# A change to a kernel

A Trainium2 kernel in raw Bass. Each change is traced through the code before it is run; then its result is given, and at the end why.

## The inputs

From the reference program:

~~~python
D_MODEL = 1024
BATCH = 1
SEQ = 256
DEPTH = 2
CHUNK = 64
N_MIXERS = 2
HEAD_SIZE = 64
N_HEADS = D_MODEL // HEAD_SIZE
D_FF = 4 * D_MODEL
CONV_WIDTH = 3
D_DECAY_LORA = 64
D_AAA_LORA = 64
D_MV_LORA = 32
D_GATE_LORA = 160
N_CONV_LAYERS = (DEPTH + 1) // 2
N_RWKV_LAYERS = DEPTH // 2
N_VRES = max(N_RWKV_LAYERS - 1, 0)
N_MOD = 6
NORM_EPS = 1e-6
GN_EPS = 64e-5
Q_BLOCK = 128
HEAD_DIM = 64
A_HEADS = D_MODEL // HEAD_DIM
A_KV_HEADS = 4
IDX_HEADS = 8
IDX_DIM = 64
TOPK_MAX = 256
B_HEADS = D_MODEL // HEAD_DIM
D_FF_2 = 4 * D_MODEL
ROPE_THETA = 10000.0
EPS = 1e-6
N_A = DEPTH // 2
N_B = DEPTH - N_A
A_Q = A_HEADS * HEAD_DIM
A_KV = A_KV_HEADS * HEAD_DIM
A_QI = IDX_HEADS * IDX_DIM
A_IN = A_Q + 2 * A_KV + A_QI + IDX_DIM + IDX_HEADS
A_SPLITS = [A_Q, A_Q + A_KV, A_Q + 2 * A_KV, A_Q + 2 * A_KV + A_QI, A_Q + 2 * A_KV + A_QI + IDX_DIM]
B_QK = B_HEADS * HEAD_DIM
B_KV_IN = 2 * B_QK + B_HEADS
_drawn_inputs = setup_inputs
def setup_inputs(seed=0):
    out = dict(first_inputs(seed))
    for name, value in second_inputs(seed + 1).items():
        if name != "x":
            out[name + "_2"] = value
    return out
def setup_inputs(seed=0):
    import zlib
    import numpy as np
    out = dict(_drawn_inputs(seed))
    spreads = {}
    factors = {'rw_w1': 6.603,
     'rw_w2': 5.769,
     'rw_a0': 2.797,
     'rw_a1': 3.127,
     'rw_a2': 2.884,
     'rw_ln_w': 2.964,
     'rw_ln_b': 4.306,
     'g_kv_2': 29.45,
     'g_attn_b_2': 28.976,
     'g_mlp_2': 4.816,
     'g_final_2': 30.468}
    for name, (base, spread) in spreads.items():
        noise = np.random.default_rng([zlib.crc32(name.encode()), seed]).standard_normal(out[name].shape)
        drawn = base * np.exp(spread * noise) if base else spread * noise
        out[name] = __import__('jax').numpy.asarray(drawn.astype(out[name].dtype))
    for name, factor in factors.items():
        out[name] = (out[name] * factor).astype(out[name].dtype)
    return out
~~~

## The kernel

This version passes the check below. Parts that the changes do not touch are left out, as marked.

~~~python
from contextlib import ExitStack
import concourse.bass as bass
import numpy as np
from concourse import mybir
ALU = mybir.AluOpType
ACT = mybir.ActivationFunctionType
F32 = mybir.dt.float32
F32R = mybir.dt.float32r
AX_X = mybir.AxisListType.X
P = 128
SEQ = 256
D = 1024
KT = D // P
QT = SEQ // P
FF = 4 * D
GROUPS = FF // D
# ... lines 17 to 21 left out
UC = 256
UPD = D // UC
# ... lines 24 to 26 left out
RD, RA, RG = 64, 64, 160
# ... lines 28 to 32 left out
VEC_ADA_B, VEC_NORM_G, VEC_CONV_W, VEC_MU = 0, 96, 128, 152
VEC_W0, VEC_A0, VEC_KK, VEC_KA, VEC_RK, VEC_LNW, VEC_LNB = 200, 208, 216, 224, 232, 240, 248
VEC_C, VEC_FINAL, VEC_GA, VEC_GKV, VEC_GB, VEC_GMLP, VEC_GFIN = 256, 264, 272, 280, 288, 296, 312
N_VEC = 320
# ... lines 37 to 41 left out
CONST_COLS, CONST_AT = {}, [0]
# ... lines 43 to 82 left out
def build(nc, A, out):
    with ExitStack() as ctx:
        sems = {}
        def sem(name):
            if name not in sems:
                sems[name] = ctx.enter_context(nc.semaphore(name))
            return sems[name]
# ... lines 90 to 95 left out
        def at(name, shape, off, dt=F32):
            return nc.alloc_sbuf_tensor_at(name, shape, dt, offset=off)
        def new(name, shape, dt=F32):
            return at(name, shape, here(4 * int(np.prod(shape[1:]))), dt)
        FM = [P, KT, SEQ]
        FMB = 4 * KT * SEQ
        NSTAGE = 4
# ... lines 103 to 106 left out
        act_off = [here(FMB) for _ in range(4)]
        h_hi, h_lo, z_hi, z_lo = (at(n, FM, o, F32R) for n, o in zip(("h_hi", "h_lo", "z_hi", "z_lo"), act_off))
        tmp_off = top[0]
        tmp = new("tmp", FM)
        sq = new("sq", FM)
        r_off = [here(FMB) for _ in range(6)]
        scr_off = here(26 * 1024)
        part_cols = [CONST_AT[i + 1] - CONST_AT[i] for i in range(3)]
        const_off = [here(4 * part_cols[0])]
        const_off += [here(4 * max(part_cols[1:]))] * 2
        const = [at(f"const{i}", [P, n], o) for i, (n, o) in enumerate(zip(part_cols, const_off))]
        vecT = new("vecT", [P, N_VEC])
        mods = [new(f"mod{i}", [P, 48]) for i in range(2)]
# ... lines 120 to 125 stand in the diff
            return const[i][:, lo - CONST_AT[i]:hi - CONST_AT[i]]
        ident, mean_w, ones_w, head_ones, head_mean, rot_w = (c_(n) for n in ("ident", "mean", "ones", "head_ones", "head_mean", "rot"))
        level_t = c_("level_t").rearrange("p (j q) -> p j q", j=6)
        admit, causal = c_("admit"), c_("causal")
        PACK = P + SEQ
        KEYS = (P, SEQ)
# ... lines 132 to 141 stand in the diff
        PADT = SEQ + 2
        u_pad = at("u_pad", [P, KT, PADT], scr_off)
# ... lines 144 to 146 left out
        RW = [at(f"rw{i}", FM, r_off[i]) for i in range(6)]
# ... lines 148 to 154 left out
        lora_in_w, lora_in_a, lora_in_g = rw_c, rw_a, rw_v
# ... lines 156 to 210 left out
        acc = [ctx.enter_context(nc.psum_tensor(f"acc{i}", [P, 2, SEQ], F32)) for i in range(4)]
        un = [ctx.enter_context(nc.psum_tensor(f"un{i}", [P, 2, SEQ], F32)) for i in range(2)]
        stat_ps = ctx.enter_context(nc.psum_tensor("stat_ps", [P, 2, SEQ], F32))
        misc = ctx.enter_context(nc.psum_tensor("misc", [P, 2, SEQ], F32))
# ... lines 215 to 230 left out
        def cols(w, c0, n=UC, r0=0):
            return [(0, n, w[r0:r0 + D, c0:c0 + n].rearrange("(t p) n -> p t n", p=P))]
# ... lines 233 to 249 left out
        U_CONV_IN = add_dense(A["conv_w_in"][0], 3 * D)
        U_CONV_OUT = add_dense(A["conv_w_out"][0], D)
        U_MLP = [add_mlp(A["mlp_w1"][0], A["mlp_w2"][0])]
# ... lines 253 to 277 left out
        NU = len(units)
# ... lines 279 to 294 left out
        N_CONV, N_MLP0, N_RW, N_MLP1, N_FIN1, N_A, N_MLP2, N_B, N_MLP3, N_OUT = range(10)
        N_MLP = [N_MLP0, N_MLP1, N_MLP2, N_MLP3]
        H_BASE = {N_CONV: 0, N_MLP0: 8, N_MLP1: 16, N_A: 24, N_MLP2: 32, N_B: 40, "B_q": 48, N_MLP3: 56}
        H_ODD_ON_POOL = [H_BASE[n] for n in (N_A, N_MLP2, N_B, N_MLP3)]
        ROPE_USE = (0, 1, 2, 3, 5, 6, 7, 8)
        ROPE_KI, ROPE_QI, ROPE_K, ROPE_Q, N_ROPE = 0, 1, 3, 4, 8
        const_in, const_b_in, x_loaded, vec_loaded, lora_loaded, bf_loaded = (sem(n) for n in ("const_in", "const_b_in", "x_loaded", "vec_loaded", "lora_loaded", "bf_loaded"))
        landed = [sem(f"unit_landed{i}") for i in range(NSTAGE)]
        hi_made, lo_made, unit_done, un_free = (sem(n) for n in ("hi_made", "lo_made", "unit_done", "un_free"))
# ... lines 304 to 319 stand in the diff
            wkv_prepare += [("t1", j, 0), ("t1", j, 1), ("dx", j, 0), ("dx", j, 1)]
        WKV_CHAIN_AFTER = (0, 1, 2, 4, 6, 8, 10, 12, 14, 16, 18, 20)
        wkv_chain = [(step, c, c // 2) for c in range(CHUNKS) for step in ("rhs", "u", "sy")]
        WKV_STEPS = []
        for n, step in enumerate(wkv_prepare):
# ... lines 325 to 332 left out
        def wkv_steps(p):
            for step, j, h in WKV_STEPS:
                chain_step = step in ("rhs", "u", "sy")
# ... lines 336 to 358 stand in the diff
                    sp.dma_start(lora1[:, :, RD:RD + RA], A["rw_a1"][0].rearrange("(t p) n -> p t n", p=P)).then_inc(lora_loaded, 16)
                    sp.dma_start(lora1[:, :, RD + RA:], A["rw_g1"][0].rearrange("(t p) n -> p t n", p=P)).then_inc(lora_loaded, 16)
                    sp.dma_start(lora_w2[0:RD, :], A["rw_w2"][0]).then_inc(lora_loaded, 16)
                    sp.dma_start(lora_w2[RD:RD + RA, :], A["rw_a2"][0]).then_inc(lora_loaded, 16)
                    sp.dma_start(lora_g2a[:, :], A["rw_g2"][0, 0:P, :]).then_inc(lora_loaded, 16)
                    sp.dma_start(lora_g2b[:, :], A["rw_g2"][0, P:RG, :]).then_inc(lora_loaded, 16)
                if u == U_MLP[1] + UPD:
                    sp.wait_ge(sem("x_ready"), 8 * N_MLP1 + 8)
                    sp.dma_start(const[2][:], A["const_table"][:, CONST_AT[2]:]).then_inc(const_b_in, 16)
# ... lines 368 to 379 stand in the diff
            sp.dma_start(out_v, out_tok[:]).then_inc(sem("stored"), 16)
            sp.wait_ge(sem("stored"), 16)
        tp_done, x_ready = sem("tp_done"), sem("x_ready")
        sq_ready, stat_done, log_done, ms_ready, root_ready = (sem(n) for n in ("sq_ready", "stat_done", "log_done", "ms_ready", "root_ready"))
# ... lines 384 to 400 left out
        f_abs, f_exp, f_one, f_log, f_ready, f_bcast, cumk_ready, cumq_ready = (
# ... lines 402 to 411 stand in the diff
            chain = sem("pool_chain")
            count = [0]
            def link(ins):
# ... lines 415 to 454 stand in the diff
            for m in (b_bd, k_bd, v_bd, ar[0], ar[1]):
                ins = G.memset(m[:], 0.0)
# ... lines 457 to 474 left out
            def build_ar(p):
# ... lines 476 to 485 left out
                G.tensor_tensor(m[:, :, P:P + CHUNK], in_chunks(rw_r, p, 0, P), wc, ALU.mult).then_inc(sem("built"), 1)
            def gate_products(p):
                spread = lambda vec: vecT[:, vec + p:vec + p + 1].to_broadcast([P, SEQ])
                link(G.tensor_tensor(rw_c[:, p, :], rw_r[:, p, :], rw_k[:, p, :], ALU.mult))
                G.tensor_tensor(rw_c[:, p, :], rw_c[:, p, :], spread(VEC_RK), ALU.mult).then_inc(rk_ready, 1)
                if p == 0:
                    pool.wait_ge(lora2_out, 20)
# ... lines 493 to 498 stand in the diff
                        pool.wait_ge(sem("inv_ready"), 12 * p + 2)
                    else:
                        pool.wait_ge(sem("t1_done"), 10 * p + 2 * (j - 2))
                    G.tensor_tensor(n_m[(j - 1) % 2][:], n_t[:], level_t[:, j, :].unsqueeze(1).to_broadcast([P, CHUNKS, P]), ALU.mult)\
# ... lines 503 to 509 left out
            for step, j in GROUP_POOL:
                if step == "weigh":
                    pool.wait_ge(yc_ready, j + 1)
                    t = slice(*GN_GROUPS[j])
                    G.tensor_tensor(rw_k[:, t, :], y_wkv[:, t, :], rw_k[:, t, :], ALU.mult).then_inc(weighed, 1)
                elif step == "gate":
                    pool.wait_ge(bonus_shifted, j + 1)
                    t = slice(2 * j, 2 * j + 2)
                    G.tensor_tensor(rw_v[:, t, :], rw_v[:, t, :], g_wkv[:, t, :], ALU.mult).then_inc(bonus_gated, 1)
                else:
# ... lines 520 to 522 left out
                    G.tensor_tensor(rw_k[:, t, :], rw_k[:, t, :], rw_v[:, t, :], ALU.add).then_inc(group_done, 1)
            def odd_lows(n):
                for k in range(1, KT, 2):
                    pool.wait_ge(h_hi_made, H_BASE[n] + k + 1)
                    G.tensor_tensor(h_lo[:, k, :], tmp[:, k, :], h_hi[:, k, :].bitcast(F32), ALU.subtract).then_inc(h_odd_made, 1)
# ... lines 528 to 551 left out
        def _(act):
# ... lines 553 to 563 left out
            def split(u):
                split_half(u, 0)
                split_half(u, 1)
            chain = sem("act_chain")
            count = [0]
            def link(ins):
                count[0] += 1
                ins.then_inc(chain, 1)
                act.wait_ge(chain, count[0])
# ... lines 573 to 588 left out
            def norm_stats(n):
                for t in range(KT):
                    square(n, t)
                norm_root(n)
            def norm_root(n):
                act.wait_ge(stat_done, n + 1)
                A_(rstd[:, 1, :], stat_ps[:, 0, :], ACT.Ln, bias=eps_norm).then_inc(log_done, 1)
                act.wait_ge(log_done, n + 1)
                A_(rstd[:, 2, :], rstd[:, 1, :], ACT.Exp, scale=-0.5).then_inc(root_ready, 1)
            def norm_split(base, hi, shift):
                for t in range(KT):
                    act.wait_ge(normed, base + t + 1)
                    if shift is None:
                        A_(hi[:, t, :], tmp[:, t, :], ACT.Copy).then_inc(h_hi_made, 1)
                    else:
                        A_(hi[:, t, :], tmp[:, t, :], ACT.Identity, bias=shift[:, t:t + 1]).then_inc(h_hi_made, 1)
            def z_split(zc, j):
                act.wait_ge(zf_ready, zf_count(zc))
                A_(z_hi[:, 2 * j:2 * j + 2, :], zf[zc % 2][:], ACT.Copy).then_inc(z_hi_made, 1)
            def evac(u, v, dst, scale=1.0):
                act.wait_ge(unit_done, u + 1)
                A_(dst, un[v % 2][:], ACT.Copy, scale=scale).then_inc(un_free, 1)
            def mlp(m, n_next):
                u, v, zc = U_MLP[m], V_MLP[m], Z_MLP[m]
                for g in range(GROUPS):
                    for j in range(UPD):
# ... lines 615 to 617 left out
                        if j < UPD - 1:
                            split(uu + 2)
                            z_split(zc + UPD * g + j, j)
                        else:
# ... lines 622 to 639 stand in the diff
                    evac(U_CONV_IN + j, V_CONV + j, dst)
# ... lines 641 to 647 stand in the diff
            def mix_split(m):
                act.wait_ge(mix_ready, m + 1)
                A_(mix_dst[m // KT][:, m % KT, :], mixf[:, m % 4, :], ACT.Copy).then_inc(mix_hi, 1)
            for t in range(KT + 2):
                if t < KT:
                    act.wait_ge(hs_normed, t + 1)
                    A_(tmp[:, t, :], tmp[:, t, :], ACT.Identity, bias=mods[1][:, t:t + 1]).then_inc(hs_shifted, 1)
# ... lines 655 to 658 left out
            def wkv_build(p):
# ... lines 660 to 669 left out
                A_(v_bd[HD:P, :, CHUNK:P], v[HD:P], ACT.Copy).then_inc(v_built, 1)
            def lora1_outs(n):
# ... lines 672 to 674 left out
                if n == 0:
                    A_(lora_h[0:RD, 0, :], acc[0][0:RD, 0, :], ACT.Tanh).then_inc(lora1_out, 1)
                elif n == 1:
                    A_(lora_h[RD:RD + RA, 1, :], acc[1][RD:RD + RA, 0, :], ACT.Copy).then_inc(lora1_out, 1)
                else:
                    A_(lora_h[:, 2, :], acc[2][:, 0, :], ACT.Sigmoid).then_inc(lora1_out, 1)
                    A_(lora_h[0:RG - P, 3, :], acc[3][0:RG - P, 0, :], ACT.Sigmoid).then_inc(lora1_out, 1)
            def lora2_outs(which):
                dst, vec = ((rw_a, VEC_A0), (rw_c, VEC_W0))[which]
                for t in range(KT):
                    if t % 2 == 0:
                        act.wait_ge(lora2_done, 4 * which + t // 2 + 1)
                    A_(dst[:, t, :], acc[t // 2][:, t % 2, :], ACT.Sigmoid, bias=vecT[:, vec + t:vec + t + 1]).then_inc(lora2_out, 1)
            for j in range(12):
                dst = (rw_k, rw_r, rw_v)[j // 4]
# ... lines 690 to 863 left out
        def _(dve):
# ... lines 865 to 867 left out
            def link(ins):
                count[0] += 1
                ins.then_inc(chain, 1)
                dve.wait_ge(chain, count[0])
# ... lines 872 to 879 left out
            def split(u):
                split_half(u, 0)
                split_half(u, 1)
            def norm_stats(n):
                dve.wait_ge(log_done, n + 1)
                V.tensor_scalar(rstd[:, 0, :], stat_ps[:, 0, :], NORM_EPS, -0.5, ALU.add, ALU.mult).then_inc(ms_ready, 1)
                dve.wait_ge(root_ready, n + 1)
                dve.wait_ge(ms_ready, n + 1)
                link(V.tensor_tensor(rstd[:, 1, :], rstd[:, 0, :], rstd[:, 2, :], ALU.mult))
                link(V.tensor_tensor(rstd[:, 1, :], rstd[:, 1, :], rstd[:, 2, :], ALU.mult))
                link(V.scalar_tensor_tensor(out=rstd[:, 2, :], in0=rstd[:, 1, :], scalar=1.5, in1=rstd[:, 2, :], op0=ALU.add, op1=ALU.mult))
# ... lines 891 to 893 left out
            def norm_split(base, g, shift, hi, lo):
                for t in range(KT + 2):
                    if t < KT:
                        if base == H_BASE["B_q"] and t % 2:
                            dve.wait_ge(h_odd_made, KT // 2 * H_ODD_ON_POOL.index(H_BASE[N_B]) + t // 2 + 1)
                        norm_mul(tmp, t, g).then_inc(normed, 1)
                    if t >= 2 and base in H_ODD_ON_POOL:
                        if t % 2 == 0:
                            k = t - 2
                            dve.wait_ge(h_hi_made, base + k + 1)
                            V.tensor_tensor(lo[:, k, :], tmp[:, k, :], hi[:, k, :].bitcast(F32), ALU.subtract).then_inc(h_lo_made, 2)
                    elif t >= 2:
                        k = t - 2
                        dve.wait_ge(h_hi_made, base + k + 1)
                        if shift is None:
                            ins = V.tensor_tensor(lo[:, k, :], tmp[:, k, :], hi[:, k, :].bitcast(F32), ALU.subtract)
                        else:
                            ins = V.scalar_tensor_tensor(out=lo[:, k, :], in0=tmp[:, k, :], scalar=shift[:, k:k + 1],
                                                         in1=hi[:, k, :].bitcast(F32), op0=ALU.add, op1=ALU.subtract)
                        ins.then_inc(h_lo_made, 1)
# ... lines 914 to 933 left out
            def mlp(m, gate):
                u, v, zc = U_MLP[m], V_MLP[m], Z_MLP[m]
                for g in range(GROUPS):
                    for j in range(UPD):
                        uu = u + 2 * UPD * g + j
                        k = zc + UPD * g + j
                        dve.wait_ge(relu_ready, 4 * GROUPS * m + UPD * g + j + 1)
# ... lines 941 to 944 left out
                        if j < UPD - 1:
                            split(uu + 2)
                            z_split(k, j)
                        else:
# ... lines 949 to 961 stand in the diff
            V.tensor_copy(vecT[:], flat(un[0])[:, 0:N_VEC]).then_inc(un_free, 1)
# ... lines 963 to 965 left out
            dve.wait_ge(silu_e, 1)
# ... lines 967 to 1014 stand in the diff
                if j < 8:
                    split(U_CONV_IN + j + 2)
                else:
                    k = j - 8
                    t0 = 2 * k
                    dve.wait_ge(unit_done, U_CONV_IN + j + 1)
# ... lines 1021 to 1030 left out
                                                         op0=ALU.mult, op1=ALU.add)
                        link(ins)
# ... lines 1033 to 1050 stand in the diff
                c = VEC_MU + 8 * which + t
                return V.scalar_tensor_tensor(out=dst, in0=sq[:, t, :], scalar=vecT[:, c:c + 1], in1=tmp[:, t, :], op0=ALU.mult, op1=ALU.add)
            mix_dst = ((h_hi, h_lo), (z_hi, z_lo), (h_hi, h_lo))
# ... lines 1054 to 1058 left out
            def mix_low(m):
                hi, lo = mix_dst[m // KT]
                if m == KT:
# ... lines 1062 to 1068 stand in the diff
                if 1 <= t <= KT:
                    k = t - 1
# ... lines 1071 to 1075 left out
            def mixes(m0, m1):
                for m in range(m0, m1 + 2):
                    if m < m1:
# ... lines 1079 to 1085 stand in the diff
                if j == 4:
                    dve.wait_ge(unit_done, U_RWK + 4)
                    mixes(2 * KT, 3 * KT)
                split(U_RWK + j + 2)
# ... lines 1090 to 1096 left out
                if j == 6:
                    for k in range(4):
                        dve.wait_ge(ss_done, k + 1)
                        V.tensor_scalar(tmp[:, 2 * k:2 * k + 2, :], acc[k][:], 1e-24, None, ALU.max).then_inc(ss_ready, 1)
# ... lines 1101 to 1105 left out
                if j == 8:
                    link(V.scalar_tensor_tensor(out=tmp[:], in0=tmp[:], scalar=-3.0, in1=sq[:], op0=ALU.add, op1=ALU.mult))
# ... lines 1108 to 1113 stand in the diff
                    for t in range(KT):
                        ins = V.tensor_scalar(tmp[:, t, :], rw_a[:, t, :], -1.0, vecT[:, VEC_KA + t:VEC_KA + t + 1], ALU.add, ALU.mult)
# ... lines 1116 to 1138 left out
            for slot in range(PAIRS + 1):
                for n, (step, p, j, h) in enumerate(wkv_steps(slot)):
                    half, half2 = slice(2 * h, 2 * h + 2), slice(2 * P * h, 2 * P * (h + 1))
                    xt = inv_t[p % 2]
                    if step == "gram":
# ... lines 1144 to 1146 left out
                        V.tensor_tensor(n_t[:, half, :], raw_n, bc4(c_("before"), 2), ALU.mult)
                        V.tensor_tensor(n_m[0][:, half, :], raw_n, bc4(level_t[:, 1, :], 2), ALU.mult)
                        link(V.tensor_tensor(lrb_t[p % 2][:, half, :], acc[h][:, :, P:P + CHUNK], bc4(c_("upto"), 2), ALU.mult))
                        V.tensor_tensor(xt[:, half, :], xt[:, half, :], bc4(ident, 2), ALU.add).then_inc(inv_ready, 1)
                    elif step == "tok":
                        raw_k = acc[2 + h]
                        V.tensor_tensor(lak_t[p % 2][:, half, :], raw_k[:, :, 0:P], bc4(c_("before"), 2), ALU.mult)
# ... lines 1154 to 1241 left out
            def scores(qt):
                dst = score[:, QUERY[qt]]
# ... lines 1244 to 1318 left out
            for t in range(KT):
                norm_mul(tmp, t, vecT[:, VEC_GFIN:VEC_GFIN + KT]).then_inc(normed, 1)
# ... lines 1321 to 1325 left out
        def _(pe):
            MM = nc.tensor.matmul
# ... lines 1328 to 1351 left out
            def sum_squares(n, t):
                pe.wait_ge(sq_ready, 8 * n + t + 1)
                if t == 0 and n:
                    pe.wait_ge(ms_ready, n)
                    pe.wait_ge(root_ready, n)
                ins = MM(stat_ps[:, 0, :], mean_w, sq[:, t, :], start=(t == 0), stop=(t == KT - 1))
                if t == KT - 1:
                    ins.then_inc(stat_done, 1)
            def norm_stats(n):
                for t in range(KT):
                    sum_squares(n, t)
            def keep_warm(v, n):
                free_bank(v)
                for _ in range(n):
                    MM(flat(un[v % 2]), ident, const[0][:, 0:2 * SEQ], start=True, stop=True)
# ... lines 1367 to 1372 stand in the diff
                sum_squares(n, KT - 2)
                sum_squares(n, KT - 1)
            def h_ready(base):
                def ready(kt):
                    if kt % 2 and base in H_ODD_ON_POOL:
                        pe.wait_ge(h_odd_made, KT // 2 * H_ODD_ON_POOL.index(base) + kt // 2 + 1)
                    else:
                        pe.wait_ge(h_lo_made, base + kt + 1)
# ... lines 1381 to 1401 stand in the diff
                ins = nc.tensor.transpose(flat0[:, P * i:P * i + n], vec_in[0:n, i, :], ident[0:n, 0:n])
            ins.then_inc(tp_done, 1)
            pe.wait_ge(x_loaded, 16)
            for j in range(4):
# ... lines 1406 to 1408 left out
                    pe.wait_ge(x_ready, 2 * (j - 1))
                for m in range(2):
# ... lines 1411 to 1446 stand in the diff
                pe.wait_ge(lora_mixed, n + 1)
                c0 = (0, RD, RD + RA)[n]
                outs = ((acc[0][0:RD, 0, :], c0, RD),), ((acc[1][RD:RD + RA, 0, :], c0, RA),), ((acc[2][:, 0, :], c0, P), (acc[3][0:RG - P, 0, :], c0 + P, RG - P))
# ... lines 1450 to 1466 left out
            for j in range(12):
                free_bank(V_RKV + j)
                unit(U_RWK + j, un[(V_RKV + j) % 2], ((h_hi, h_lo), (z_hi, z_lo), (h_hi, h_lo))[j // 4],
# ... lines 1470 to 1472 left out
                if 7 <= j <= 8:
# ... lines 1474 to 1479 stand in the diff
                            ins = MM(acc[k][:, m, :], head_ones, tmp[:, 2 * k + m, :], start=True, stop=True)
# ... lines 1481 to 1591 left out
            def attention(kind, k_of, v_of):
                b = HEADS * kind
                for i in range(-3, HEADS + 1):
# ... lines 1595 to 1604 left out
                    if 0 <= i < HEADS:
# ... lines 1606 to 1609 left out
                        dst = flat((stat_ps, misc)[i % 2])
# ... lines 1611 to 1732 left out
~~~

## The check

Each version is built for the chip and then run in the instruction-level simulator with its race detector on. The run must end, and the outputs must be finite and agree with the reference within bounds. A version can fail by a data race, a semaphore race, a deadlock, NaN or inf, wrong values, a read of memory that it has not written, or a refusal by the build. The simulator fills memory that was never written with NaN and refuses most reads of bytes that still belong to an earlier tile. The race detector takes semaphore waits and drains, with what follows from them, as order. Queue order serves between TensorE's matmuls and transposes, except in the row-tile case below; on another engine it does not order a compute instruction's write after an earlier compute instruction's read, whatever the distance. It also counts as data races, when nothing orders them, two engines on one PSUM bank and 32-partition quadrant, reads included; two matmuls from different row tiles of one tiling mode into one bank and quadrant; and two Pool instructions in which different Q7 cores both read or both write the same 16 partitions, the cores being counted from each operand's start partition. A wait on an engine's compute instruction covers its earlier compute instructions. Most reads of SBUF or PSUM bytes last written under another tensor's name are refused, padding included.

## Change 1, to the kernel above

~~~diff
--- before.py
+++ after.py
@@ -120,6 +120,7 @@
         gain = new("gain", [P, 4, KT])
         small = new("small", [P, 64])
         rstd = new("rstd", [P, 3, SEQ])
+        c_rep = new("c_rep", [P, KT, 32])
         def c_(name):
             lo, hi = CONST_COLS[name]
             i = max(i for i in range(3) if CONST_AT[i] <= lo)
@@ -132,10 +133,9 @@
         QUERY = (slice(0, P), slice(P, PACK))
         x_in = at("x_in", [P, QT, D], scr_off)
         vec_in = at("vec_in", [P, 3, P], scr_off + 8192)
-        ada_acc = at("ada_acc", [P, 6 * D], r_off[0])
-        ada_first = [at(f"ada_first{i}", [P, KT, UC], o) for i, o in enumerate(act_off + [tmp_off] + r_off[3:6])]
-        ada_dve = ada_first[6]
-        ada_pool = [ada_first[5], ada_first[7]]
+        ada_off = act_off + [tmp_off] + r_off[0:5]
+        ada_buf = [at(f"ada_buf{i}", [P, 2, D], o) for i, o in enumerate(ada_off)]
+        ada_row = [at(f"ada_row{i}", [P, 2 * P], r_off[5] + 1024 * i) for i in range(2)]
         c_silu = small[:, 0:8]
         eps_norm, eps_group = small[:, 32:33], small[:, 33:34]
         b_gate = at("b_gate", FM, scr_off + 16 * 1024)
@@ -304,16 +304,28 @@
         VEC_DMAS = 2
         def freed(v):
             return v + 1 if v < V_X else v - 3
-        N_ADA = 6 * D // UC
+        ADA_SETS = 12
+        ADA_PIECES = 4
+        N_ADA = ADA_SETS * ADA_PIECES
         ADA_FIRST = 8
-        ADA_PE = (2, 7)
-        ADA_ORDER = (2, 0, 1, 3, 4, 7, 5, 6)
-        ADA_DVE = (1, 3, 5) + tuple(range(9, 20, 2)) + tuple(range(N_ADA + 2, 2 * N_ADA, 3))
-        ADA_POOL = tuple(a for a in range(2 * N_ADA) if a not in ADA_DVE + ADA_PE)
-        def ada_cols(a):
-            return cols(A["ada_w"][a // N_ADA], a % N_ADA * UC)[0][2]
-        def ada_count(units_of, a_end):
-            return sum(a < a_end for a in units_of)
+        ADA_ONCE, ADA_RING = 5, 5
+        def ada_slot(k):
+            return k if k < ADA_ONCE else ADA_ONCE + (k - ADA_ONCE) % ADA_RING
+        def ada_landing(k):
+            return (k - ADA_FIRST) // ADA_RING + 1
+        def ada_src(k):
+            s, q = k // ADA_PIECES, k % ADA_PIECES
+            w = A["ada_w"][s // 6]
+            return w[2 * P * q:2 * P * (q + 1), D * (s % 6):D * (s % 6 + 1)].rearrange("(t p) n -> p t n", p=P)
+        def ada_after(slot):
+            return ADA_FIRST + slot if ADA_FIRST + slot < N_ADA else None
+        def ada_set_copied_at(slot):
+            return slot // 4 + 2 if slot % 4 == 3 and slot // 4 + 2 < ADA_SETS else None
+        def ada_set_turned_at(slot):
+            return ada_set_copied_at(slot - 1) if slot else None
+        def ada_set_added_at(slot):
+            return ada_set_copied_at(slot - 2) if slot > 1 else None
+        S_CONV, S_OUT, S_MLP = 0, 12, 16
         WKV_LEVELS = range(1, 6)
         wkv_prepare = [("gram", 0, 0), ("gram", 0, 1), ("tok", 0, 0), ("tok", 0, 1), ("x1", 0, 0), ("x1", 0, 1)]
         for j in WKV_LEVELS:
@@ -336,23 +348,28 @@
                 if 0 <= p - chain_step < PAIRS:
                     yield step, p - chain_step, j, h
         block = ctx.enter_context(nc.Block())
+        ada_first_landed = [sem(f"ada_first_landed{i}") for i in range(ADA_FIRST)]
+        ada_landed = [sem(f"ada_landed{i}") for i in range(ADA_RING)]
+        ada_used, ada_copied, ada_turned, ada_added = (sem(n) for n in ("ada_used", "ada_copied", "ada_turned", "ada_added"))
+        const_mid_in = sem("const_mid_in")
         @block.sync
         def _(sp):
             sp.dma_start(vec_in[:, 0:2, :], A["vec_table"][0:2 * P].rearrange("(t r) q -> r t q", r=P)).then_inc(vec_loaded, 16)
             sp.dma_start(vec_in[0:N_VEC - 2 * P, 2, :], A["vec_table"][2 * P:]).then_inc(vec_loaded, 16)
-            for i in range(2):
-                sp.dma_start(const[i][:], A["const_table"][:, CONST_AT[i]:CONST_AT[i + 1]]).then_inc(const_in, 16)
+            sp.dma_start(const[0][:], A["const_table"][:, CONST_AT[0]:CONST_AT[1]]).then_inc(const_in, 16)
             sp.dma_start(x_in[:], A["x"][0].rearrange("(a p) d -> p a d", p=P)).then_inc(x_loaded, 16)
-            for a in range(ADA_FIRST):
-                sp.dma_start(ada_first[a][:], ada_cols(a)).then_inc(sem(f"ada_first_landed{a}"), 16)
-            ada_at = [U_CONV_IN + NSTAGE] + [U_CONV_IN + 2 * k + 8 for k in range(5)] + [U_MLP[0] + 1] +\
-                [U_MLP[0] + 8 * g + d + 7 for g in range(GROUPS) for d in (UPD, UPD + 2)][:-1]
             def load_unit(u):
                 if u >= NSTAGE:
                     sp.wait_ge(lo_made, 2 * (u - NSTAGE + 1))
                 for lo, hi, src in units[u]:
                     sp.dma_start(stage[u % NSTAGE][:, :, lo:hi], src).then_inc(landed[u % NSTAGE], 32 // len(units[u]))
-            for u in range(NU):
+            for k in range(ADA_FIRST):
+                if k == ADA_FIRST - 1:
+                    load_unit(0)
+                sp.dma_start(ada_buf[ada_slot(k)][:], ada_src(k)).then_inc(ada_first_landed[k], 16)
+            for u in range(1, NU):
+                if u == U_MLP[0] + 8:
+                    sp.dma_start(const[1][:], A["const_table"][:, CONST_AT[1]:CONST_AT[2]]).then_inc(sem("const_mid_in"), 16)
                 if u == U_RWK + NSTAGE:
                     sp.wait_ge(sem("x_ready"), 8 * N_RW + 8)
                     sp.dma_start(lora1[:, :, 0:RD], A["rw_w1"][0].rearrange("(t p) n -> p t n", p=P)).then_inc(lora_loaded, 16)
@@ -368,12 +385,6 @@
                 if u == U_F:
                     sp.wait_ge(sem("x_ready"), 8 * N_MLP2 + 8)
                     sp.dma_start(b_f[:], A["b_f_2"].rearrange("(h a) -> h a", a=1)).then_inc(bf_loaded, 16)
-                if u in ada_at:
-                    k = ada_at.index(u) + ada_count(ADA_DVE, ADA_FIRST)
-                    if u == ada_at[0]:
-                        sp.wait_ge(sem("ada_summed_pe"), 1)
-                    sp.wait_ge(sem("ada_dve_done"), k)
-                    sp.dma_start(ada_dve[:], ada_cols(ADA_DVE[k])).then_inc(sem("ada_dve_landed"), 16)
                 load_unit(u)
             out_v = out[0].rearrange("(a p) d -> p a d", p=P)
             sp.wait_ge(un_free, freed(V_OUT + 3))
@@ -402,10 +413,7 @@
             sem(n) for n in ("f_abs", "f_exp", "f_one", "f_log", "f_ready", "f_bcast", "cumk_ready", "cumq_ready"))
         qk_done, max_ready, exp_done, sum_ready, p0_ready, p1_ready, pt_done, pt_out, pv_done = (
             sem(n) for n in ("qk_done", "max_ready", "exp_done", "sum_ready", "p0_ready", "p1_ready", "pt_done", "pt_out", "pv_done"))
-        silu_e, silu_ready, ada_summed_pe = sem("silu_e"), sem("silu_ready"), sem("ada_summed_pe")
-        ada_first_landed = [sem(f"ada_first_landed{a}") for a in range(ADA_FIRST)]
-        ada_pool_landed = [sem(f"ada_pool_landed{i}") for i in range(2)]
-        ada_dve_landed, ada_dve_done, ada_pool_done, ada_summed = (sem(n) for n in ("ada_dve_landed", "ada_dve_done", "ada_pool_done", "ada_summed"))
+        silu_e, silu_ready, rep_ready = sem("silu_e"), sem("silu_ready"), sem("rep_ready")
         @block.gpsimd
         def _(pool):
             G = nc.gpsimd
@@ -415,40 +423,18 @@
                 count[0] += 1
                 ins.then_inc(chain, 1)
                 pool.wait_ge(chain, count[0])
-            n_first = ada_count(ADA_POOL, ADA_FIRST)
-            def load_ada(k):
-                pool.dma_start(ada_pool[k % 2][:], ada_cols(ADA_POOL[k])).then_inc(ada_pool_landed[k % 2], 16)
-            pool.wait_ge(sem("silu_ready"), 1)
-            for k, a in enumerate(ADA_POOL):
-                if k < n_first:
-                    pool.wait_ge(ada_first_landed[a], 16)
-                    w = ada_first[a]
-                else:
-                    if a >= N_ADA > ADA_POOL[k - 1]:
-                        pool.wait_ge(ada_summed, 4)
-                    pool.wait_ge(ada_pool_landed[k % 2], 16 * ((k - n_first) // 2 + 1))
-                    w = ada_pool[k % 2]
-                link(G.tensor_tensor(w[:], w[:], c_silu.unsqueeze(2).to_broadcast([P, KT, UC]), ALU.mult))
-                link(G.tensor_tensor(w[:, 0:4, :], w[:, 0:4, :], w[:, 4:8, :], ALU.add))
-                link(G.tensor_tensor(w[:, 0:2, :], w[:, 0:2, :], w[:, 2:4, :], ALU.add))
-                G.tensor_tensor(ada_acc[:, a % N_ADA * UC:(a % N_ADA + 1) * UC], w[:, 0, :], w[:, 1, :], ALU.add).then_inc(ada_pool_done, 1)
-                if k == n_first - 1:
-                    pool.wait_ge(ada_pool_done, n_first)
-                    pool.wait_ge(ada_dve_done, ada_count(ADA_DVE, ADA_FIRST))
-                    pool.wait_ge(ada_summed_pe, 1)
-                    load_ada(n_first)
-                    load_ada(n_first + 1)
-                elif n_first <= k and k + 2 < len(ADA_POOL):
-                    pool.wait_ge(ada_pool_done, k + 1)
-                    load_ada(k + 2)
+            for k in range(ADA_FIRST, N_ADA):
+                if k == ADA_FIRST:
+                    pool.wait_ge(ada_first_landed[k - 1], 16)
+                if k >= ADA_ONCE + ADA_RING:
+                    pool.wait_ge(ada_used, k - ADA_RING + 1)
+                pool.dma_start(ada_buf[ada_slot(k)][:], ada_src(k)).then_inc(ada_landed[ada_slot(k) - ADA_ONCE], 16)
             for m in range(KT):
                 pool.wait_ge(mix_hi, m + 1)
                 G.tensor_tensor(h_lo[:, m, :], mixf[:, m % 4, :], h_hi[:, m, :].bitcast(F32), ALU.subtract).then_inc(mix_lo, 1)
             pool.wait_ge(sem("xx_ready"), KT)
             for dst, which in ((lora_in_w, 1), (lora_in_a, 4), (lora_in_g, 5)):
                 mu = vecT[:, VEC_MU + 8 * which:VEC_MU + 8 * which + 8].unsqueeze(2).to_broadcast([P, KT, SEQ])
-                if dst is lora_in_g:
-                    pool.wait_ge(sem("ada_summed_pe"), 6)
                 link(G.tensor_tensor(dst[:], sq[:], mu, ALU.mult))
                 G.tensor_tensor(dst[:], dst[:], tmp[:], ALU.add).then_inc(sem("lora_mixed"), 1)
             pool.wait_ge(sem("lora2_done"), 8)
@@ -493,6 +479,7 @@
                 G.tensor_tensor(rw_k[:, p, :], g_wkv[:, p, :], spread(VEC_LNW), ALU.mult).then_inc(sem("gate_weighed"), 1)
             build_bk(0)
             build_ar(0)
+            pool.wait_ge(const_mid_in, 16)
             for p in range(PAIRS):
                 for j in WKV_LEVELS[1:]:
                     if j == 2:
@@ -622,18 +609,31 @@
                             split_half(uu + 2, 0)
                             z_split(zc + UPD * g + j, j)
                             split_half(uu + 2, 1)
+                            if m == 0:
+                                copy_set(ada_set_copied_at(S_MLP + 2 * UPD * g + j))
                     if g < GROUPS - 1:
                         for j in range(UPD):
                             split(u + 2 * UPD * g + UPD + j + 2)
+                        if m == 0:
+                            copy_set(ada_set_copied_at(S_MLP + 2 * UPD * g + 2 * UPD - 1))
                     else:
                         last_splits(u + 2 * UPD * g + UPD, n_next)
+            def copy_set(s):
+                if s is None:
+                    return
+                act.wait_ge(ada_used, ADA_PIECES * (s + 1))
+                if s >= 2:
+                    act.wait_ge(ada_turned, s - 1)
+                A_(ada_row[s % 2][:], misc[:, s % 2, :], ACT.Copy).then_inc(ada_copied, 1)
             load_tables(6)
             act.wait_ge(un_free, freed(V_VEC))
             A_(small[:, 8:16], vecT[:, VEC_C:VEC_C + KT], ACT.Exp, scale=-1.0).then_inc(silu_e, 1)
             norm_stats(N_CONV)
+            copy_set(0)
             split(0)
+            copy_set(1)
+            norm_split(H_BASE[N_CONV], h_hi, mods[0][:, 0:8])
             split(1)
-            norm_split(H_BASE[N_CONV], h_hi, mods[0][:, 0:8])
             for j in range(12):
                 if j < 8:
                     dst = (b_gate if j < 4 else tmp)[:, 2 * (j % 4):2 * (j % 4) + 2, :]
@@ -641,7 +641,9 @@
                 split(U_CONV_IN + j + 2)
                 if j >= 8:
                     z_split(Z_CONV + j - 8, j - 8)
+                copy_set(ada_set_copied_at(S_CONV + j))
             last_splits(U_CONV_OUT, N_MLP0)
+            copy_set(ada_set_copied_at(S_OUT + UPD - 1))
             norm_split(H_BASE[N_MLP0], h_hi, mods[0][:, 24:32])
             mlp(0, N_RW)
             mix_dst = (h_hi, z_hi, h_hi)
@@ -949,13 +951,15 @@
                             split_half(uu + 2, 0)
                             z_split(k, j)
                             split_half(uu + 2, 1)
+                        if m == 0:
+                            add_set(ada_set_added_at(S_MLP + 2 * UPD * g + j))
                     for j in range(UPD):
                         if g < GROUPS - 1:
                             split(u + 2 * UPD * g + UPD + j + 2)
                         else:
                             last_residuals(u + 2 * UPD * g + UPD, gate, j)
-                        if m == 0 and j in (0, 2):
-                            ada()
+                        if m == 0:
+                            add_set(ada_set_added_at(S_MLP + 2 * UPD * g + UPD + j))
             V.memset(eps_norm, NORM_EPS)
             V.memset(eps_group, GN_EPS)
             dve.wait_ge(tp_done, 1)
@@ -967,48 +971,32 @@
             link(V.tensor_scalar(small[:, 16:24], small[:, 8:16], 1.0, None, ALU.add))
             link(V.reciprocal(small[:, 24:32], small[:, 16:24]))
             V.tensor_tensor(c_silu, vecT[:, VEC_C:VEC_C + KT], small[:, 24:32], ALU.mult).then_inc(silu_ready, 1)
+            dve.wait_ge(silu_ready, 1)
+            V.tensor_copy(c_rep[:], c_silu.unsqueeze(2).to_broadcast([P, KT, 32])).then_inc(rep_ready, 1)
             for j in range(2, 4):
                 dve.wait_ge(tp_done, 2 + j)
                 V.tensor_copy(x[:, 2 * j:2 * j + 2, :], un[(V_X + j) % 2][:]).then_inc(x_ready, 2)
-            dve.wait_ge(silu_ready, 1)
-            ada_done = [0]
-            def ada():
-                k = ada_done[0]
-                ada_done[0] += 1
-                a = ADA_DVE[k]
-                if a < ADA_FIRST:
-                    dve.wait_ge(ada_first_landed[a], 16)
-                    w = ada_first[a]
-                else:
-                    dve.wait_ge(ada_dve_landed, 16 * (k + 1 - ada_count(ADA_DVE, ADA_FIRST)))
-                    w = ada_dve
-                    if a >= N_ADA > ADA_DVE[k - 1]:
-                        dve.wait_ge(ada_summed, 4)
-                dst = ada_acc[:, a % N_ADA * UC:(a % N_ADA + 1) * UC]
-                link(V.tensor_scalar(dst, w[:, 0, :], c_silu[:, 0:1], None, ALU.mult))
-                for t in range(1, KT):
-                    ins = V.scalar_tensor_tensor(out=dst, in0=w[:, t, :], scalar=c_silu[:, t:t + 1], in1=dst, op0=ALU.mult, op1=ALU.add)
-                    if t < KT - 1:
-                        link(ins)
-                ins.then_inc(ada_dve_done, 1)
-            def mod_out(layer, c0, c1, k):
-                dve.wait_ge(ada_summed_pe, k)
-                V.tensor_tensor(mods[layer][:, c0:c1], misc[:, 0, c0:c1], vecT[:, VEC_ADA_B + 48 * layer + c0:VEC_ADA_B + 48 * layer + c1],
-                                ALU.add).then_inc(ada_summed, 1)
-                dve.wait_ge(ada_summed, k)
+            def add_set(s):
+                if s is None:
+                    return
+                dve.wait_ge(ada_turned, s + 1)
+                by_block = lambda m: m.rearrange("p (j b) -> p j b", b=2)
+                turned = stat_ps[:, s % 2, :].rearrange("p (b j r) -> p j b r", b=2, r=32)[:, :, :, 0]
+                c0 = 8 * (s % 6)
+                V.tensor_tensor(by_block(mods[s // 6][:, c0:c0 + 8]), turned, by_block(vecT[:, VEC_ADA_B + 8 * s:VEC_ADA_B + 8 * s + 8]),
+                                ALU.add).then_inc(ada_added, 1)
+                dve.wait_ge(ada_added, s + 1)
             def mod_gain(layer, sub):
                 link(V.scalar_tensor_tensor(out=gain[:, 2 * layer + sub, :], in0=mods[layer][:, 24 * sub + 8:24 * sub + 16], scalar=1.0,
                                             in1=vecT[:, VEC_NORM_G + 8 * (2 * layer + sub):VEC_NORM_G + 8 * (2 * layer + sub) + 8],
                                             op0=ALU.add, op1=ALU.mult))
-            ada()
             norm_stats(N_CONV)
-            for _ in range(1, ada_count(ADA_DVE, ADA_FIRST)):
-                ada()
             split(0)
-            split(1)
-            mod_out(0, 0, 16, 1)
+            add_set(0)
+            add_set(1)
             mod_gain(0, 0)
             norm_split(H_BASE[N_CONV], gain[:, 0, :], mods[0][:, 0:8], h_hi, h_lo)
+            split(1)
             link(V.memset(u_pad[:, :, 0:2], 0.0))
             conv_w = [vecT[:, VEC_CONV_W + 8 * k:VEC_CONV_W + 8 * k + 8] for k in range(3)]
             for j in range(12):
@@ -1033,18 +1021,14 @@
                     V.tensor_tensor(zf[(Z_CONV + k) % 2][:], conv_y[:], b_gate[:, t0:t0 + 2, :], ALU.mult).then_inc(zf_ready, 1)
                     split(U_CONV_IN + j + 2)
                     z_split(Z_CONV + k, k)
-                if j % 2:
-                    ada()
-            mod_out(0, 16, 24, 2)
+                add_set(ada_set_added_at(S_CONV + j))
             for j in range(UPD):
                 last_residuals(U_CONV_OUT, mods[0][:, 16:24], j)
+                add_set(ada_set_added_at(S_OUT + j))
             norm_stats(N_MLP0)
-            mod_out(0, 24, 40, 3)
             mod_gain(0, 1)
             norm_split(H_BASE[N_MLP0], gain[:, 1, :], mods[0][:, 24:32], h_hi, h_lo)
-            mod_out(0, 40, 48, 4)
             mlp(0, mods[0][:, 40:48])
-            mod_out(1, 0, 24, 5)
             mod_gain(1, 0)
             norm_stats(N_RW)
             def mix(dst, t, which):
@@ -1062,7 +1046,6 @@
                     dve.wait_ge(mix_lo, KT)
                 dve.wait_ge(mix_hi, m + 1)
                 V.tensor_tensor(lo[:, m % KT, :], mixf[:, m % 4, :], hi[:, m % KT, :].bitcast(F32), ALU.subtract).then_inc(mix_lo, 1)
-            dve.wait_ge(ada_pool_done, len(ADA_POOL))
             for t in range(KT + 1):
                 if t < KT:
                     norm_mul(tmp, t, gain[:, 2, :]).then_inc(hs_normed, 1)
@@ -1079,7 +1062,6 @@
                         mix_in(m)
                     if m - 2 >= m0:
                         mix_low(m - 2)
-            mod_out(1, 24, 48, 6)
             mod_gain(1, 1)
             mixes(KT, 2 * KT)
             for j in range(12):
@@ -1108,6 +1090,7 @@
                     link(V.scalar_tensor_tensor(out=rw_kk[:], in0=rw_kk[:], scalar=0.5, in1=tmp[:], op0=ALU.mult, op1=ALU.mult))
                 if j == 9:
                     dve.wait_ge(lora2_out, 16)
+                    dve.wait_ge(const_mid_in, 16)
                     for t in range(KT):
                         ins = V.tensor_tensor_scan(rw_c[:, t, :], c_("resets"), rw_c[:, t, :], 0.0, ALU.mult, ALU.add)
                     ins.then_inc(cum_ready, 1)
@@ -1367,6 +1350,8 @@
             def last_units(u, n, ready, first=True):
                 for j in range(UPD):
                     unit(u + j, acc[j], (z_hi, z_lo), ready if j == 0 else None, first=first)
+                    if u == U_CONV_OUT:
+                        ada_piece(S_OUT + j)
                     if j:
                         sum_squares(n, 2 * j - 2)
                         sum_squares(n, 2 * j - 1)
@@ -1381,21 +1366,53 @@
                 return ready
             def z_ready(zc):
                 return lambda kt: pe.wait_ge(z_lo_made, zc + kt // 2 + 1) if kt % 2 == 0 else None
+            def ada_products(k):
+                s, q = k // ADA_PIECES, k % ADA_PIECES
+                if k < ADA_FIRST:
+                    pe.wait_ge(ada_first_landed[k], 16)
+                else:
+                    pe.wait_ge(ada_landed[ada_slot(k) - ADA_ONCE], 16 * ada_landing(k))
+                if k == 0:
+                    pe.wait_ge(rep_ready, 1)
+                if q == 0 and s >= 2:
+                    pe.wait_ge(ada_copied, s - 1)
+                for t in range(2):
+                    for j in range(4):
+                        ins = MM(misc[32 * j:32 * j + 32, s % 2, :], c_rep[:, 2 * q + t, :], ada_buf[ada_slot(k)][:, t, 2 * P * j:2 * P * (j + 1)],
+                                 start=(q == 0 and t == 0), stop=(q == ADA_PIECES - 1 and t == 1), skip_group_check=True)
+                ins.then_inc(ada_used, 1)
+            def turn_set(s):
+                pe.wait_ge(ada_copied, s + 1)
+                if s == 0:
+                    pe.wait_ge(ms_ready, 1)
+                    pe.wait_ge(root_ready, 1)
+                if s >= 2:
+                    pe.wait_ge(ada_added, s - 1)
+                for b in range(2):
+                    ins = nc.tensor.transpose(stat_ps[:, s % 2, P * b:P * b + P], ada_row[s % 2][:, P * b:P * b + P], ident)
+                ins.then_inc(ada_turned, 1)
+            def ada_piece(slot):
+                if ada_after(slot) is not None:
+                    ada_products(ada_after(slot))
+                if ada_set_turned_at(slot) is not None:
+                    turn_set(ada_set_turned_at(slot))
             def mlp(m, n, n_next):
                 u, v, zc = U_MLP[m], V_MLP[m], Z_MLP[m]
                 for g in range(GROUPS):
                     for j in range(UPD):
                         free_bank(v + UPD * g + j)
                         unit(u + 2 * UPD * g + j, un[(v + j) % 2], (h_hi, h_lo), h_ready(H_BASE[n]) if g == 0 and j == 0 else None)
+                        if m == 0:
+                            ada_piece(S_MLP + 2 * UPD * g + j)
                     if g == GROUPS - 1:
-                        if m == 0:
-                            ada_sum(0, 24, 5)
                         last_units(u + 2 * UPD * g + UPD, n_next, z_ready(zc + UPD * g), first=False)
                         continue
                     for j in range(UPD):
                         unit(u + 2 * UPD * g + UPD + j, acc[j], (z_hi, z_lo), z_ready(zc + UPD * g) if j == 0 else None,
                              first=(g == 0), last=False)
-            pe.wait_ge(const_in, 32)
+                        if m == 0:
+                            ada_piece(S_MLP + 2 * UPD * g + UPD + j)
+            pe.wait_ge(const_in, 16)
             pe.wait_ge(vec_loaded, 16 * VEC_DMAS)
             flat0 = flat(un[0])
             for i, n in enumerate((P, P, N_VEC - 2 * P)):
@@ -1411,36 +1428,16 @@
                     for a in range(QT):
                         ins = nc.tensor.transpose(un[(V_X + j) % 2][:, m, P * a:P * a + P], x_in[:, a, P * (2 * j + m):P * (2 * j + m) + P], ident)
                 ins.then_inc(tp_done, 1)
-            def ada_sum(c0, c1, k):
-                if k > 1:
-                    pe.wait_ge(ada_summed, k - 1)
-                per = UC // P
-                for c in (range(c0, c1) if k > 1 else [per * a + m for a in ADA_ORDER for m in range(per)]):
-                    a = (N_ADA if k >= 5 else 0) + c * P // UC
-                    if a in ADA_PE:
-                        pe.wait_ge(silu_ready, 1)
-                        pe.wait_ge(ada_first_landed[a], 16)
-                        for t in range(KT):
-                            ins = MM(misc[:, 0, c:c + 1], ada_first[a][:, t, c * P % UC:c * P % UC + P], c_silu[:, t:t + 1],
-                                     start=(t == 0), stop=(t == KT - 1))
-                        continue
-                    if c * P % UC == 0:
-                        a_end = a + 1
-                        pe.wait_ge(ada_dve_done, ada_count(ADA_DVE, a_end))
-                        pe.wait_ge(ada_pool_done, ada_count(ADA_POOL, a_end))
-                    ins = MM(misc[:, 0, c:c + 1], ada_acc[:, P * c:P * c + P], ones_w[:, 0:1], start=True, stop=True)
-                ins.then_inc(ada_summed_pe, 1)
-            norm_stats(N_CONV)
-            ada_sum(0, 16, 1)
+            for k in range(ADA_FIRST):
+                ada_products(k)
+            turn_set(0)
+            turn_set(1)
             for j in range(12):
                 free_bank(V_CONV + j)
                 unit(U_CONV_IN + j, un[(V_CONV + j) % 2], (h_hi, h_lo), h_ready(H_BASE[N_CONV]) if j == 0 else None)
-            ada_sum(16, 24, 2)
+                ada_piece(S_CONV + j)
             last_units(U_CONV_OUT, N_MLP0, z_ready(Z_CONV))
-            ada_sum(24, 40, 3)
-            ada_sum(40, 48, 4)
             mlp(0, N_MLP0, N_RW)
-            ada_sum(24, 48, 6)
             def lora1_products(n):
                 if n == 0:
                     pe.wait_ge(lora_loaded, 16 * 7)
@@ -1474,6 +1471,7 @@
                     lora2_products(j - 7)
                 if j == 6:
                     pe.wait_ge(lora1_out, 4)
+                    pe.wait_ge(const_mid_in, 16)
                     for k in range(4):
                         pe.wait_ge(kksq_ready, k + 1)
                         for m in range(2):
~~~

### Trace

1. The hunks in order.
- Allocations: adds `c_rep` (1 KiB per partition). Replaces `ada_acc` and `ada_first` by ten `ada_buf` over act_off, tmp_off and r_off[0:5], plus two `ada_row` in r_off[5].
- Schedule helpers: 12 sets of 4 pieces, ring slots 5 to 9.
- Semaphores and SP: per-piece `ada_first_landed`, `const_mid_in`, and const[1] loaded later. The old ada loads go.
- Pool: multiplies replaced by ada DMAs for k = 8 to 47. `const_mid_in` wait before the pair loop.
- ACT: `copy_set` reads `misc` and writes `ada_row`. The order of split(1) and norm_split changes.
- DVE: `c_rep`, and `add_set` reading `stat_ps`. `ada` and `mod_out` go.
- PE: `ada_products`, `turn_set` and `ada_piece` added. `ada_sum` goes, and so does the call `norm_stats(N_CONV)`. The const wait becomes 16, with `const_mid_in` waits added.

2. Sizes. `ada_buf` is 2 * 1024 * 4 = 8192 bytes, equal to FMB = 4 * 8 * 256 = 8192. `ada_row` is 256 * 4 = 1024 bytes at spacing 1024. Both fit. The only growth is the 1 KiB of `c_rep`; the full total cannot be formed from the printed lines.

3. Operand legality of the new products. Stationary `c_rep[:, 2*q+t, :]` is [128, 32] and moving is [128, 256]. The output is `misc[32*j:32*j+32, s%2, :]`, starting at 0, 32, 64 or 96. The Trainium skill's TensorE page allows exactly these output starts as column tiles. All four products use K = 128, so there is no second row tile. The operands are F32 in SBUF and the output is fp32 in PSUM. Legal.

4. Does a start flag destroy another set? `misc` is [P, 2, 256] fp32, one 2 KiB bank. Set 1 starts at k = 4 with `start=(q == 0 and t == 0)`, clearing the bits of the whole bank in each quadrant. The Trainium skill's PSUM page says only bits are cleared, not data. Set 0 made its last product at k = 3, so its half keeps its numbers. Within a set, the four j go to different quadrants. This closes.

5. Landing and reuse. k = 0 to 7 land in slots 0 to 7, each with its own semaphore. Pool issues k = 8 and 9 to slots 8 and 9 (r_off[3], r_off[4]) without a wait on use; nothing earlier occupies them. k = 10 goes to 5 + 5 % 5 = slot 5 after `ada_used` >= 6, so piece 5 was consumed. k = 12 goes to slot 7 after 8. k = 13 goes to slot 8 after 9, where piece 8 was. The last, k = 47, goes to slot 7 after 43, where piece 42 was. `ada_landing(47)` = 39 // 5 + 1 = 8, and slot 7 receives k = 12, 17, ..., 47, which is eight landings. The counts agree.

6. `c_rep` before its first read: DVE writes `c_silu`, waits `silu_ready` 1, copies and increments `rep_ready`. PE does `pe.wait_ge(rep_ready, 1)` at k = 0. Closed.

7. PE start-up. After the x transposes, PE runs `ada_products(0)` to `(7)`, needing only landed loads and `rep_ready`. `ada_used` reaches 8. Then `turn_set(0)` runs `pe.wait_ge(ada_copied, 1)`, followed by `pe.wait_ge(ms_ready, 1)` and `pe.wait_ge(root_ready, 1)`. Who makes these?

8. `ada_copied` comes from ACT `copy_set(0)`, which stands after `norm_stats(N_CONV)` in ACT order. That call squares eight tiles, then `norm_root(0)` does `act.wait_ge(stat_done, n + 1)`, that is stat_done >= 1. `ms_ready` comes from DVE `norm_stats(0)` after `dve.wait_ge(log_done, 1)`, and log_done comes from the same ACT `norm_root(0)` after stat_done. Everything rests on stat_done = 1.

9. Who increments `stat_done`? The printed increment is in PE `sum_squares`, at `t == KT - 1`: `ins.then_inc(stat_done, 1)`. Its printed callers are PE `norm_stats` and `last_units`. Before the change PE called `norm_stats(N_CONV)` just ahead of `ada_sum(0, 16, 1)`. The diff removes both and adds only the k loop, two `turn_set` calls and `ada_piece(S_CONV + j)`. `last_units(U_CONV_OUT, N_MLP0, ...)` stands far later and serves n = 1.

10. Could a left-out line supply the sum for n = 0? The three left-out lines inside `for j in range(4)` of the x transposes are unchanged by the diff. Had they already made the n = 0 sum, the passing version would have incremented stat_done twice for n = 0. The waits `stat_done, n + 1` would then be one too loose for every later norm. The exact count n + 1 means the removed call was the one that served n = 0. No added line calls `sum_squares` or `norm_stats` on PE.

11. State at the stop. PE waits at ada_copied >= 1 with value 0. ACT waits at stat_done >= 1 with value 0. DVE waits at log_done >= 1 with value 0. Pool has issued k = 12 and waits at ada_used >= 9 with value 8. SP has loaded stages 0 to 3 and waits at a `lo_made` value that needs the splits DVE has not begun. No engine can move.

12. Remaining places. ACT `copy_set(2)` reads bank `misc` after ada_used 12. PE at slot 4 issues `ada_products(12)` into the same bank and quadrants, waiting only for `ada_copied` 2. That pair has no order either. `turn_set(4)` fills `stat_ps[:, 0, :]` at slot 12, and `sum_squares(1, 0)` then writes the same half without a wait on `ada_added`. Both are bank conflicts in the design, but each lies behind ACT's first `copy_set`, which is never reached. Delayed const[1] has `const_mid_in` waits on PE, DVE and Pool, also beyond the stop.

13. Does a race come before the stop? Before it PE alone touches `misc`, and `copy_set(0)` has not run. The eight first buffers lie over h_hi, h_lo, z_hi, z_lo, tmp and r regions whose printed first writers come after norm_stats. Squares go to `sq`, which is outside the buffers. None is found.

14. Ranking: the missing PE sum for N_CONV stops every schedule, ahead of the later unordered PSUM bank accesses. The forecast is a hang, with PE, ACT and DVE all waiting on a statistic that no instruction produces.

Verdict before the run: it deadlocks (chance of passing: 2 in 100).

### Result

The version deadlocked.

~~~text
DeadlockException: Deadlock detected!
simulate(): machine quiescent with 18 timeline(s) still parked — deadlock:
  core 0 I-1099: parked on SemWait { wait: SyncWait { sync_type: semaphore, id: 136, ant_name: Some("stat_done"), wait_mode: sem_ge_imm, wait_value: Some(1), wait_reg: None }, receive_overhead_ns: 8 }
  core 0 I-201: parked on SemWait { wait: SyncWait { sync_type: semaphore, id: 111, ant_name: Some("lo_made"), wait_mode: sem_ge_imm, wait_value: Some(2), wait_reg: None }, receive_overhead_ns: 0 }
  core 0 I-3543: parked on SemWait { wait: SyncWait { sync_type: semaphore, id: 137, ant_name: Some("log_done"), wait_mode: sem_ge_imm, wait_value: Some(1), wait_reg: None }, receive_overhead_ns: 7 }
[cut]
~~~

## Trying a fix

Step 9 found it: `stat_done` stays below 1, which parks I-1099; I-3543 lacks `log_done`, I-201 `lo_made` 2. The message is cut. PE needs `norm_stats(N_CONV)` before the pieces. Step 12's bank conflicts, and `turn_set(1)` beside `add_set(0)`, need waits too.

~~~diff
--- before.py
+++ after.py
@@ -1338,4 +1338,6 @@
                     pe.wait_ge(ms_ready, n)
                     pe.wait_ge(root_ready, n)
+                if t == 0 and n == N_MLP0:
+                    pe.wait_ge(ada_added, 5)
                 ins = MM(stat_ps[:, 0, :], mean_w, sq[:, t, :], start=(t == 0), stop=(t == KT - 1))
                 if t == KT - 1:
@@ -1375,6 +1377,6 @@
                 if k == 0:
                     pe.wait_ge(rep_ready, 1)
-                if q == 0 and s >= 2:
-                    pe.wait_ge(ada_copied, s - 1)
+                if q == 0 and s >= 1:
+                    pe.wait_ge(ada_copied, s)
                 for t in range(2):
                     for j in range(4):
@@ -1387,6 +1389,6 @@
                     pe.wait_ge(ms_ready, 1)
                     pe.wait_ge(root_ready, 1)
-                if s >= 2:
-                    pe.wait_ge(ada_added, s - 1)
+                if s >= 1:
+                    pe.wait_ge(ada_added, s)
                 for b in range(2):
                     ins = nc.tensor.transpose(stat_ps[:, s % 2, P * b:P * b + P], ada_row[s % 2][:, P * b:P * b + P], ident)
@@ -1429,4 +1431,5 @@
                         ins = nc.tensor.transpose(un[(V_X + j) % 2][:, m, P * a:P * a + P], x_in[:, a, P * (2 * j + m):P * (2 * j + m) + P], ident)
                 ins.then_inc(tp_done, 1)
+            norm_stats(N_CONV)
             for k in range(ADA_FIRST):
                 ada_products(k)
~~~

The sum lets ACT reach `copy_set(0)`. Each set then starts in `misc` after the previous copy, and each turn follows the previous addition. Five additions precede the N_MLP0 sum, so set 4 survives. The new waits look acyclic, since `add_set(4)` likely needs only units issued before that sum. Left-out bodies of `last_residuals`, and whether `mean_w` lies in `const[0]`, remain the risk; passing is likelier than not. Chance of passing: 77 in 100.

The patched version passed the check.

The run confirms that the check passes with the restored `norm_stats(N_CONV)` and the bank waits together; it was not on a chip, and no hunk was tested alone. By the code the patch cures the hang and orders the shared banks no more than they need. The overlaps its new waits give up were all on a shared bank: piece 4 now waits for `copy_set(0)`, the first piece of each set from set 3 on, set 6 apart, for the copy of the set before it, `turn_set(1)` for `add_set(0)`, and the `N_MLP0` sum for `add_set(4)`. The restored sum need not stand before all the pieces: in the failing version it had only to precede `turn_set(0)`, and with the new waits it has to precede piece 4. The forecast rested on left-out lines: the bodies of `last_residuals` and the place of `mean_w`.

## Why change 1 failed

The deciding rule comes from the code: a wait needs an increment that can be reached. Before the change, PE's own `norm_stats(N_CONV)`, ahead of `ada_sum(0, 16, 1)`, supplied it. The Trainium skill's page on hangs names unsatisfiable semaphore waits as a cause, so a chip running this order would hang too.

The trace in hindsight. The forecast was right. Step 9 decided it, and steps 7 and 8 supplied the chain.

Step 10 reasoned about left-out lines; the printed wait on `stat_done` with value 1 settles that doubt.

Step 12's two later conflicts hold by the code but were not run in the failing version, since they lie behind the stop. The list was not complete: `ada_products(4)`, with s = 1, had no wait on `copy_set(0)`, and `turn_set(1)` had none on `add_set(0)`, though each pair shares a bank. The patched version waits for `ada_copied` >= s and `ada_added` >= s from s = 1 on, and adds `pe.wait_ge(ada_added, 5)` before the `N_MLP0` sum.

To carry over. When a change replaces a block on one engine's queue, list each semaphore increment that the deleted calls made, and check that every remaining wait on it still has a producer that can be reached without that wait having passed.
